# A change to a kernel

A Trainium2 kernel in Tile for eight cores. Each change is traced through the code before it is run; then its result is given, and at the end why.

## The inputs

From the reference program:

~~~python
D_MODEL = 2048
BATCH = 1
SEQ = 1024
DEPTH = 1
N_META = 16
MIX_WIDTH = D_MODEL
CONV_HEADS = 8
CONV_CH = MIX_WIDTH // 2
CONV_K = 31
POOL_WINDOWS = (2, 4, 8, 16)
POOL_GROUPS = len(POOL_WINDOWS)
POOL_CH = MIX_WIDTH - CONV_CH
POOL_GROUP_CH = POOL_CH // POOL_GROUPS
IN_COLS = 2 * CONV_CH + POOL_CH
N_EXPERT_GROUPS = 4
EXPERTS_PER_GROUP = 8
N_EXPERTS = N_EXPERT_GROUPS * EXPERTS_PER_GROUP
TOP_K = 2
EXPERT_HIDDEN = D_MODEL // 4
EXPERT_BLOCK = 128
DEEPNORM_ALPHA = (2.0 * DEPTH) ** 0.25
DEEPNORM_BETA = (8.0 * DEPTH) ** -0.25
LN_EPS = 1e-5
kernel_name = "hymba_conformer_pool_hmoe_deepnorm"
_first_inputs = setup_float32
_narrow_inputs = setup_float32
~~~

The reference program's inputs, by name, type and shape, before any split over the cores:

~~~text
x: bfloat16 [1, 1024, 2048]
meta_tokens: bfloat16 [16, 2048]
ln_in_g: bfloat16 [2048]
ln_in_b: bfloat16 [2048]
w_in: bfloat16 [1, 2048, 3072]
b_in: bfloat16 [1, 3072]
conv_w: bfloat16 [1, 31, 1, 1024]
conv_b: bfloat16 [1, 1024]
conv_ln_g: bfloat16 [1, 1024]
conv_ln_b: bfloat16 [1, 1024]
pool_w: bfloat16 [1, 4, 256, 256]
pool_b: bfloat16 [1, 4, 256]
pool_scale: bfloat16 [1, 1024]
w_out: bfloat16 [1, 2048, 2048]
b_out: bfloat16 [1, 2048]
ln_mix_g: bfloat16 [1, 2048]
ln_mix_b: bfloat16 [1, 2048]
router_group_w: bfloat16 [1, 2048, 4]
router_group_b: bfloat16 [1, 4]
router_expert_w: bfloat16 [1, 2048, 32]
router_expert_b: bfloat16 [1, 32]
w_gate: bfloat16 [1, 32, 2048, 512]
w_up: bfloat16 [1, 32, 2048, 512]
w_down: bfloat16 [1, 32, 512, 2048]
ln_ffn_g: bfloat16 [1, 2048]
ln_ffn_b: bfloat16 [1, 2048]
~~~

## The kernel

This version passes the check below. Parts that the changes do not touch are left out, as marked.

~~~python
import concourse.bass as bass
import concourse.tile as tile
from concourse import mybir
BF = mybir.dt.bfloat16
F32 = mybir.dt.float32
I32 = mybir.dt.int32
U32 = mybir.dt.uint32
ACT = mybir.ActivationFunctionType
ALU = mybir.AluOpType
GROUPS = [list(range(8))]
ALPHA = 2.0 ** 0.25
# ... lines 12 to 18 stand in the diff
        "conv_w": (None, None, None, cg),
        "conv_b": (None, cg),
# ... lines 21 to 29 stand in the diff
    shape = list(v.shape)
    shape[axis] = n
    return v.to_broadcast(shape)
def kernel(tc, ins, outs):
    nc = tc.nc
    out = outs[0]
    pid = nc.partition_id()
    half = pid // 4
    cg = pid % 4
    dram = tc.tile_pool(name="dram", bufs=1, space=bass.MemoryType.DRAM)
    arena_p = tc.tile_pool(name="arena", bufs=1)
    keep_p = tc.tile_pool(name="keep", bufs=1)
    with dram as dr, arena_p as arena, keep_p as keep:
        K = 1024
# ... lines 44 to 50 stand in the diff
        nc.scalar.dma_start(out=hx[14:30, 0, :], in_=ins["meta_tokens"][:, :])
        nc.scalar.dma_start(out=hx[0:30, 1, :], in_=ins["x"][0, 482:512, :])
        for i in range(4):
            nc.sync.dma_start(out=xt[i][:], in_=ins["x"][0, bass.ds(half * 512 + i * 128, 128), :])
        w_in = at([128, 3, 16, 256], BF, "w_in", 48 * K)
        for j in (0, 1, 2):
            for q in range(2):
                nc.sync.dma_start(
                    out=w_in[:, j, q * 8:(q + 1) * 8, :],
                    in_=ins["w_in"][0, q * 1024:(q + 1) * 1024, bass.ds(cg * 256 + j * 1024, 256)].rearrange("(k p) c -> p k c", p=128),
                )
        wo = [at([128, 4, 2048], BF, f"wo{q}", (96 + 16 * q) * K) for q in range(4)]
        ident = keep.tile([128, 128], BF, name="ident")
        nc.gpsimd.memset(ident[:], 1.0)
        nc.gpsimd.affine_select(out=ident[:], in_=ident[:], pattern=[[1, 128]], compare_op=ALU.is_equal, fill=0.0, base=0, channel_multiplier=-1)
        identf = keep.tile([128, 128], F32, name="identf")
        nc.vector.tensor_copy(identf[:], ident[:])
        ones = keep.tile([128, 128], BF, name="ones")
        nc.vector.memset(ones[:], 1.0)
        upper = keep.tile([128, 128], BF, name="upper")
# ... lines 71 to 78 stand in the diff
        nc.gpsimd.iota(iP[:], pattern=[[0, 1]], base=0, channel_multiplier=1, allow_small_or_imprecise_dtypes=True)
        tab = keep.tile([128, 8], F32, name="tab")
        for g in range(4):
            nc.vector.memset(tab[:, g:g + 1], 1.0 / (2 << g))
            nc.vector.memset(tab[:, g + 4:g + 5], 1.0 / (2 << g))
        tab2 = keep.tile([128, 8], F32, name="tab2")
        nc.vector.memset(tab2[:, 0:4], 0.0)
        nc.vector.memset(tab2[:, 4:8], 1.0)
        invw = keep.tile([128, 1], F32, name="invw")
        nc.vector.tensor_copy(invw[:], tab[:, bass.ds(pid, 1)])
        mpad = keep.tile([128, 1], F32, name="mpad")
        nc.vector.tensor_copy(mpad[:], tab2[:, bass.ds(pid, 1)])
        mixg = at([128, 2048], BF, "mixg", 24 * K)
        mixb = at([128, 2048], BF, "mixb", 28 * K)
        h1 = keep.tile([128, 2048], BF, name="h1")
        def rstd_of(pool, var, n, tag):
            r = pool.tile([128, 1], F32, name="rstd" + tag)
            t = pool.tile([128, 1], F32, name="vare" + tag)
            nc.vector.tensor_scalar(out=t[:n], in0=var, scalar1=EPS, scalar2=None, op0=ALU.add)
            nc.gpsimd.tensor_tensor(out=r[:n], in0=t[:n], in1=mhalf[:n], op=ALU.pow)
            return r
        def ln_stats(pool, src, n, tag):
            st = pool.tile([128, 4, 6], F32, name="st" + tag)
            for c in range(4):
                nc.vector.bn_stats(out=st[:n, c, :], in_=src[:n, c * 512:(c + 1) * 512])
            mv = pool.tile([128, 2], F32, name="mv" + tag)
            nc.vector.bn_aggr(out=mv[:n], in_=st[:n])
            return mv, rstd_of(pool, mv[:n, 1:2], n, tag)
        with tc.tile_pool(name="pa", bufs=1) as pa:
# ... lines 108 to 116 left out
            addrows("lig", ins["ln_in_g"][:], 16)
            addrows("lib", ins["ln_in_b"][:], 16)
            for j, nm in enumerate(("ba", "bg", "bu")):
                nc.sync.dma_start(out=rows[r0:r0 + 2, :], in_=ins["b_in"][0, bass.ds(cg * 256 + j * 1024, 256)].rearrange("(n p) -> n p", p=128))
                vec[nm] = r0
                r0 += 2
            addrows("cb", ins["conv_b"][0, :], 2)
            addrows("pb", ins["pool_b"][0, 0, :], 2)
            addrows("ps", ins["pool_scale"][0, :], 2)
            addrows("clg", ins["conv_ln_g"][0, :], 8)
            addrows("clb", ins["conv_ln_b"][0, :], 8)
            cw = pa.tile([32, 256], BF, name="cw")
            nc.scalar.dma_start(out=cw[0:31, :], in_=ins["conv_w"][0, :, 0, :])
            pw = pa.tile([128, 2, 256], BF, name="pw")
            nc.scalar.dma_start(out=pw[:], in_=ins["pool_w"][0, 0].rearrange("(k p) e -> p k e", p=128))
            cols = keep.tile([128, 64], F32, name="cols")
            cwT = pa.tile([128, 2, 32], BF, name="cwT")
            psA = tc.tile_pool(name="psA", bufs=2, space=bass.MemoryType.PSUM)
            with psA as ps:
                tp0 = ps.tile([128, 64], BF, name="tp0", tag="tp")
                nc.tensor.transpose(tp0[:], rows[:], ident[:64, :64])
                nc.vector.tensor_copy(cols[:], tp0[:])
                for ct in range(2):
                    tp1 = ps.tile([128, 32], BF, name="tp1", tag="tp")
                    nc.tensor.transpose(tp1[:, :31], cw[:31, ct * 128:(ct + 1) * 128], ident[:31, :31])
# ... lines 142 to 145 left out
                nc.vector.tensor_mul(pbs[:], cols[:, vec["pb"]:vec["pb"] + 2], cols[:, vec["ps"]:vec["ps"] + 2])
                diag = at([128, 2, 31, 128], BF, "diag", 32 * K)
                for ct in range(2):
                    nc.gpsimd.tensor_tensor(
                        out=diag[:, ct], in0=bcast(ident[:], 1, 31),
                        in1=bcast(cwT[:, ct, :31], 2, 128), op=ALU.mult)
                hsel = at([32, 2048], BF, "hsel", 132 * K)
                nc.vector.tensor_copy(hsel[:30].unsqueeze(1), hx[:30, bass.ds(half, 1), :])
                srcs = [(hsel, 30)] + [(xt[i], 128) for i in range(4)]
                for i, (t, n) in enumerate(srcs):
                    mv, rs = ln_stats(pa, t, n, f"f{i}")
                    nc.vector.tensor_scalar(out=t[:n], in0=t[:n], scalar1=mv[:n, 0:1], scalar2=rs[:n], op0=ALU.subtract, op1=ALU.mult)
                hT = at([128, 16, NT], BF, "hT", 72 * K)
                for kt in range(16):
                    tp = ps.tile([128, NT], BF, name="tpx", tag="tp")
                    ks = slice(kt * 128, (kt + 1) * 128)
                    nc.tensor.transpose(tp[:, 0:30], hsel[:30, ks], ident[:30, :30])
                    for i in range(4):
                        nc.tensor.transpose(tp[:, 30 + i * 128:158 + i * 128], xt[i][:, ks], ident[:])
                    if kt % 2 == 0:
                        nc.scalar.activation(hT[:, kt, :], tp[:], ACT.Identity, bias=col("lib", kt), scale=col("lig", kt))
                    else:
                        nc.vector.tensor_scalar(out=hT[:, kt, :], in0=tp[:], scalar1=col("lig", kt), scalar2=col("lib", kt), op0=ALU.mult, op1=ALU.add)
                NH = NT // 2
                def proj(j, ct):
                    p = ps.tile([128, 2, 512], F32, name="pj", tag="big")
                    for s in range(2):
                        for kt in range(16):
                            nc.tensor.matmul(p[:, s, :NH], lhsT=w_in[:, j, kt, ct * 128:(ct + 1) * 128],
                                             rhs=hT[:, kt, s * NH:(s + 1) * NH], start=(kt == 0), stop=(kt == 15))
# ... lines 176 to 179 left out
                for ct in range(2):
                    pg = proj(1, ct)
                    sig = pa.tile([128, 2, NH], BF, name="sig")
                    nc.scalar.activation(sig[:], pg[:, :, :NH], ACT.Sigmoid, bias=col("bg", ct))
                    pv = proj(0, ct)
                    v = pa.tile([128, NT], BF, name=f"v{ct}")
                    nc.vector.scalar_tensor_tensor(out=v[:].rearrange("p (a b) -> p a b", a=2), in0=pv[:, :, :NH], scalar=col("ba", ct), in1=sig[:], op0=ALU.add, op1=ALU.mult)
                    nc.vector.tensor_scalar(out=v[:, 0:14], in0=v[:, 0:14], scalar1=mpad[:], scalar2=None, op0=ALU.mult)
                    vt.append(v)
# ... lines 189 to 191 left out
                for ct in range(2):
                    pu = proj(2, ct)
                    u = pa.tile([128, NT], F32, name="u")
                    nc.scalar.activation(u[:].rearrange("p (a b) -> p a b", a=2), pu[:, :, :NH], ACT.Identity, bias=col("bu", ct))
                    cs = pa.tile([128, NT + 1], F32, name="cs")
                    nc.vector.memset(cs[:, 0:1], 0.0)
                    nc.vector.tensor_tensor_scan(out=cs[:, 1:NT + 1], data0=onesf[:], data1=u[:], initial=0.0, op0=ALU.mult, op1=ALU.add)
                    win = pa.tile([128, 512], F32, name="win")
                    nc.vector.tensor_tensor(out=win[:], in0=cs[:, 31:543], in1=cs[:, bass.ds(31 - wwin, 512)], op=ALU.subtract)
                    nc.vector.scalar_tensor_tensor(out=d[:, ct, :], in0=win[:], scalar=invw[:], in1=u[:, 30:], op0=ALU.mult, op1=ALU.subtract)
                for ct in range(2):
                    pc = ps.tile([128, 512], F32, name="pc", tag="c")
                    for k in range(31):
                        nc.tensor.matmul(pc[:], lhsT=diag[:, ct, k, :], rhs=vt[ct][:, k:k + 512], start=(k == 0), stop=(k == 30))
                    nc.scalar.activation(send[:, :, ct, :], pc[:].rearrange("p (s t) -> p s t", s=8), ACT.Identity, bias=col("cb", ct))
                for et in range(2):
                    pp = ps.tile([128, 512], F32, name="pp", tag="c")
                    for ct in range(2):
                        nc.tensor.matmul(pp[:], lhsT=pw[:, ct, et * 128:(et + 1) * 128], rhs=d[:, ct, :], start=(ct == 0), stop=(ct == 1))
                    nc.scalar.activation(send[:, :, 2 + et, :], pp[:].rearrange("p (s t) -> p s t", s=8), ACT.Identity, bias=pbs[:, et:et + 1], scale=col("ps", et))
            for q in range(4):
                nc.sync.dma_start(out=wo[q][:], in_=ins["w_out"][0, q * 512:(q + 1) * 512, :].rearrange("(k p) c -> p k c", p=128))
            xo = at([128, 2048], BF, "xo", 0)
            lig = at([128, 2048], BF, "ligb", 4 * K)
            lib = at([128, 2048], BF, "libb", 8 * K)
            bo = at([128, 2048], BF, "bob", 12 * K)
            res = at([128, 2048], F32, "res", 16 * K)
            nc.sync.dma_start(out=xo[0:64, :], in_=ins["x"][0, bass.ds(pid * 64, 64), :])
            nc.sync.dma_start(out=xo[64:128, :], in_=ins["x"][0, bass.ds(pid * 64 + 512, 64), :])
            nc.sync.dma_start(out=lig[:], in_=ins["ln_in_g"][:].unsqueeze(0).to_broadcast([128, 2048]))
            nc.sync.dma_start(out=lib[:], in_=ins["ln_in_b"][:].unsqueeze(0).to_broadcast([128, 2048]))
            nc.sync.dma_start(out=bo[:], in_=ins["b_out"][0:1, :].to_broadcast([128, 2048]))
            nc.sync.dma_start(out=mixg[:], in_=ins["ln_mix_g"][0:1, :].to_broadcast([128, 2048]))
            nc.sync.dma_start(out=mixb[:], in_=ins["ln_mix_b"][0:1, :].to_broadcast([128, 2048]))
            mvo, rso = ln_stats(pa, xo, 128, "o")
            nc.vector.tensor_scalar(out=res[:], in0=xo[:], scalar1=mvo[:, 0:1], scalar2=rso[:], op0=ALU.subtract, op1=ALU.mult)
            nc.gpsimd.tensor_mul(res[:], res[:], lig[:])
            nc.gpsimd.tensor_add(res[:], res[:], lib[:])
# ... lines 230 to 237 stand in the diff
                inc = cc.remote_dma_broadcast_einops(recv[:], send[:], remote_sem=s0, rearrange="R p S c t -> S p R c t")
                cc.wait_inc(s0, inc, acquire=[recv[:]])
            psB = tc.tile_pool(name="psB", bufs=1, space=bass.MemoryType.PSUM)
            with psB as ps:
                sq = at([128, 8, 128], BF, "sq", 80 * K)
                rv = recv[:].rearrange("p r c t -> p r (c t)")
                nc.vector.tensor_mul(sq[:], rv[:, :, 0:128], rv[:, :, 0:128])
                pst = ps.tile([128, 2, 128], F32, name="pst")
                rh = recv[:].rearrange("p (h g) c t -> p h g c t", h=2)
                sqh = sq[:].rearrange("p (h g) (c t) -> p h g c t", h=2, c=2)
                for w, src in enumerate((rh, sqh)):
                    for kt in range(8):
                        nc.tensor.matmul(pst[:, w, :], lhsT=ones[:], rhs=src[:, :, kt // 2, kt % 2, :], start=(kt == 0), stop=(kt == 7))
                mu = pa.tile([128, 128], F32, name="mu")
                nc.scalar.mul(mu[:], pst[:, 0, :], 1.0 / 1024)
                musq = pa.tile([128, 128], F32, name="musq")
                nc.vector.tensor_mul(musq[:], mu[:], mu[:])
                var = pa.tile([128, 128], F32, name="var")
                nc.vector.scalar_tensor_tensor(out=var[:], in0=pst[:, 1, :], scalar=1.0 / 1024, in1=musq[:], op0=ALU.mult, op1=ALU.subtract)
                nc.vector.tensor_scalar(out=var[:], in0=var[:], scalar1=0.0, scalar2=EPS, op0=ALU.max, op1=ALU.add)
                sd = pa.tile([128, 128], F32, name="sd")
                nc.scalar.activation(sd[:], var[:], ACT.Sqrt)
                rsd = pa.tile([128, 128], F32, name="rsd")
                nc.vector.reciprocal(rsd[:], sd[:])
                z = at([128, 2, 4, 2, 64], F32, "z", 72 * K)
                for h in range(2):
                    m_b = bcast(bcast(mu[:, h * 64:(h + 1) * 64], 1, 2), 1, 4)
                    r_b = bcast(bcast(rsd[:, h * 64:(h + 1) * 64], 1, 2), 1, 4)
                    nc.vector.tensor_tensor(out=z[:, h], in0=rh[:, h, :, 0:2, :], in1=m_b, op=ALU.subtract)
                    nc.vector.tensor_tensor(out=z[:, h], in0=z[:, h], in1=r_b, op=ALU.mult)
                yc = at([128, 8, 2, 64], BF, "yc", 82 * K)
                for kt in range(8):
                    nc.scalar.activation(yc[:, kt], z[:, :, kt // 2, kt % 2, :], ACT.Silu, bias=col("clb", kt), scale=col("clg", kt))
                yp = at([128, 4, 2, 2, 64], BF, "yp", 84 * K)
                for h in range(2):
                    nc.gpsimd.tensor_copy(yp[:, :, :, h, :], rh[:, h, :, 2:4, :])
                pm = [ps.tile([128, 512], F32, name=f"pm{n}") for n in range(4)]
                order = list(range(8, 16)) + list(range(8))
                for oi, kt in enumerate(order):
                    for n in range(4):
                        lhsT = yp[:, (kt - 8) // 2, kt % 2] if kt >= 8 else yc[:, kt]
                        nc.tensor.matmul(pm[n][:], lhsT=lhsT, rhs=wo[kt // 4][:, kt % 4, n * 512:(n + 1) * 512], start=(oi == 0), stop=(oi == 15))
                st = pa.tile([128, 4, 6], F32, name="stm")
                for n in range(4):
                    sl = slice(n * 512, (n + 1) * 512)
                    nc.vector.tensor_tensor(out=res[:, sl], in0=pm[n][:], in1=res[:, sl], op=ALU.add)
                    nc.vector.bn_stats(out=st[:, n, :], in_=res[:, sl])
                mvm = pa.tile([128, 2], F32, name="mvm")
                nc.vector.bn_aggr(out=mvm[:], in_=st[:])
# ... lines 287 to 296 stand in the diff
                nc.scalar.dma_start(out=rw[:, :, 4:36], in_=ins["router_expert_w"][0].rearrange("(k p) g -> p k g", p=128))
                rb = pa.tile([128, 36], BF, name="rb")
                nc.scalar.dma_start(out=rb[:, 0:4], in_=ins["router_group_b"][0:1, :].to_broadcast([128, 4]))
                nc.scalar.dma_start(out=rb[:, 4:36], in_=ins["router_expert_b"][0:1, :].to_broadcast([128, 32]))
                h1T = at([128, 16, 128], BF, "h1T", 76 * K)
                for q in range(2):
                    tq = ps.tile([128, 8, 128], BF, name="tq")
                    for k in range(8):
                        kt = q * 8 + k
                        nc.tensor.transpose(tq[:, k, :], h1[:, kt * 128:(kt + 1) * 128], ident[:])
                    nc.scalar.copy(h1T[:, q * 8:(q + 1) * 8, :], tq[:])
                plg = ps.tile([128, 36], F32, name="plg")
                for kt in range(16):
                    nc.tensor.matmul(plg[:], lhsT=h1T[:, kt, :], rhs=rw[:, kt, :], start=(kt == 0), stop=(kt == 15))
                lg = pa.tile([128, 40], F32, name="lg")
                nc.vector.memset(lg[:, 4:8], -1e30)
                nc.vector.tensor_tensor(out=lg[:, 0:4], in0=plg[:, 0:4], in1=rb[:, 0:4], op=ALU.add)
                nc.vector.tensor_tensor(out=lg[:, 8:40], in0=plg[:, 4:36], in1=rb[:, 4:36], op=ALU.add)
                gm = pa.tile([128, 8], F32, name="gm")
                gi = pa.tile([128, 8], U32, name="gi")
                nc.vector.max(out=gm[:], in_=lg[:, 0:8])
# ... lines 318 to 321 left out
                nc.vector.tensor_scalar(out=pen[:], in0=iR[:, 0:4], scalar1=gif[:], scalar2=-1e30, op0=ALU.not_equal, op1=ALU.mult)
                em = pa.tile([128, 4, 8], F32, name="em")
                nc.vector.tensor_tensor(out=em[:], in0=lg[:, 8:40].rearrange("p (a b) -> p a b", a=4), in1=bcast(pen[:], 2, 8), op=ALU.add)
                emf = em[:].rearrange("p a b -> p (a b)")
                et8 = pa.tile([128, 8], F32, name="et8")
                ei8 = pa.tile([128, 8], U32, name="ei8")
                nc.vector.max(out=et8[:], in_=emf)
                nc.vector.max_index(out=ei8[:], in_max=et8[:], in_values=emf)
                ef = pa.tile([128, 2], F32, name="ef")
                nc.vector.tensor_copy(ef[:], ei8[:, 0:2])
                ngm = pa.tile([128, 2], F32, name="ngm")
                nc.vector.tensor_scalar(out=ngm[:, 0:1], in0=gm[:, 0:1], scalar1=-1.0, scalar2=None, op0=ALU.mult)
                nc.vector.tensor_scalar(out=ngm[:, 1:2], in0=et8[:, 0:1], scalar1=-1.0, scalar2=None, op0=ALU.mult)
                eg = pa.tile([128, 4], F32, name="eg")
                gs = pa.tile([128, 1], F32, name="gs")
                nc.scalar.activation(eg[:], lg[:, 0:4], ACT.Exp, bias=ngm[:, 0:1], accum_out=gs[:])
                p2 = pa.tile([128, 1], F32, name="p2")
                nc.scalar.activation(p2[:], et8[:, 1:2], ACT.Exp, bias=ngm[:, 1:2])
                den = pa.tile([128, 1], F32, name="den")
                nc.vector.scalar_tensor_tensor(out=den[:], in0=p2[:], scalar=1.0, in1=gs[:], op0=ALU.add, op1=ALU.mult)
                g12 = pa.tile([128, 2], F32, name="g12")
                nc.vector.reciprocal(g12[:, 0:1], den[:])
# ... lines 344 to 351 stand in the diff
                GT = pa.tile([32, 128], F32, name="GT")
                nc.vector.tensor_copy(GT[:], pgt[:])
                GrT = keep.tile([32, 128], F32, name="GrT")
                with tc.collective(replica_groups=GROUPS, shared_outs=[GrT[:]], sems=1) as cc:
# ... lines 356 to 476 stand in the diff
            ev = at([128, 8, 2048], BF, "ev", 32 * K)
            with tc.collective(replica_groups=GROUPS, shared_outs=[ev[:]], sems=1) as cc:
                (s4,) = cc.sems
                inc = cc.remote_dma_broadcast_einops(ev[:], fin[:], remote_sem=s4, repeat="R p f -> S p R f")
                cc.wait_inc(s4, inc, acquire=[ev[:]])
            for h in range(2):
                nc.sync.dma_start(out=out[0, h * 512:(h + 1) * 512, :].rearrange("(r t) d -> t r d", r=8), in_=ev[h * 64:(h + 1) * 64, :, :])
~~~

## The check

Each version is built for the chip and then run in the instruction-level simulator with its race detector on. The run must end, and the outputs must be finite and agree with the reference within bounds. A version can fail by a data race, a semaphore race, a deadlock, NaN or inf, wrong values, a read of memory that it has not written, or a refusal by the build. The simulator fills memory that was never written with NaN and refuses most reads of bytes that still belong to an earlier tile. Tile gives a tile its slot at its first write; tiles of one tag take their slots in the order in which the code first writes them, while other ready work may be reordered; a deadlock over slots is found when the kernel is built. The race detector takes semaphore waits and drains, with what follows from them, as order. Queue order serves between TensorE's matmuls and transposes, except in the row-tile case below; on another engine it does not order a compute instruction's write after an earlier compute instruction's read, whatever the distance. It also counts as data races, when nothing orders them, two engines on one PSUM bank and 32-partition quadrant, reads included; two matmuls from different row tiles of one tiling mode into one bank and quadrant; and two Pool instructions in which different Q7 cores both read or both write the same 16 partitions, the cores being counted from each operand's start partition. A wait on an engine's compute instruction covers its earlier compute instructions. Most reads of SBUF or PSUM bytes last written under another tensor's name are refused, padding included.

## Change 1, to the kernel above

~~~diff
--- before.py
+++ after.py
@@ -12,7 +12,6 @@
 EPS = 1e-5
 HALO = 30
 NT = 512 + HALO
-NBLK = 2
 def input_shard_spec():
     cg = ("core_b", "hbm")
     return {
@@ -21,9 +20,6 @@
         "pool_w": (None, cg, None, None),
         "pool_b": (None, cg, None),
         "pool_scale": (None, cg),
-        "w_gate": (None, ("core_a", "core_b", "hbm"), None, None),
-        "w_up": (None, ("core_a", "core_b", "hbm"), None, None),
-        "w_down": (None, ("core_a", "core_b", "hbm"), None, None),
     }
 def bcast(ap, axis, n):
     v = ap.unsqueeze(axis)
@@ -44,7 +40,7 @@
         def at(shape, dt, name, off):
             return arena.tile(shape, dt, name=name, offset=off)
         hall = dr.tile([1024, 2048], BF, name="hall")
-        part = dr.tile([1152, 2048], BF, name="part")
+        part = [dr.tile([1024, 1024], BF, name=f"part{i}") for i in range(2)]
         xt = [at([128, 2048], BF, f"x{i}", 136 * K + 4 * K * i) for i in range(4)]
         hx = at([32, 2, 2048], BF, "hx", 152 * K)
         nc.vector.memset(hx[:, 0, :], 0.0)
@@ -71,8 +67,10 @@
         nc.gpsimd.affine_select(out=upper[:], in_=ones[:], pattern=[[1, 128]], compare_op=ALU.is_gt, fill=0.0, base=0, channel_multiplier=-1)
         mhalf = keep.tile([128, 1], F32, name="mhalf")
         nc.vector.memset(mhalf[:], -0.5)
-        it128 = keep.tile([128, 128], F32, name="it128")
-        nc.gpsimd.iota(it128[:], pattern=[[1, 128]], base=0, channel_multiplier=0, allow_small_or_imprecise_dtypes=True)
+        it256 = keep.tile([128, 256], BF, name="it256")
+        nc.gpsimd.iota(it256[:], pattern=[[1, 256]], base=0, channel_multiplier=0, allow_small_or_imprecise_dtypes=True)
+        itx = keep.tile([128, 32], F32, name="itx")
+        nc.gpsimd.iota(itx[:].rearrange("p (a b) -> p a b", a=8), pattern=[[1, 8], [8, 4]], base=0, channel_multiplier=0, allow_small_or_imprecise_dtypes=True)
         iR = keep.tile([128, 8], F32, name="iR")
         nc.gpsimd.iota(iR[:], pattern=[[1, 8]], base=0, channel_multiplier=0, allow_small_or_imprecise_dtypes=True)
         iP = keep.tile([128, 1], F32, name="iP")
@@ -230,8 +228,9 @@
             nc.vector.scalar_tensor_tensor(out=res[:], in0=res[:], scalar=ALPHA, in1=bo[:], op0=ALU.mult, op1=ALU.add)
             zt = at([128, 2048], BF, "zt", 92 * K)
             nc.gpsimd.memset(zt[:], 0.0)
-            for a in range(9):
-                nc.sync.dma_start(out=part[a * 128:(a + 1) * 128, :], in_=zt[:])
+            for hp in part:
+                for a in range(4):
+                    nc.sync.dma_start(out=hp[a * 256:(a + 1) * 256, :].rearrange("(p a) d -> p (a d)", p=128), in_=zt[:])
             recv = pa.tile([128, 8, 4, 64], BF, name="recv")
             with tc.collective(replica_groups=GROUPS, shared_outs=[recv[:]], sems=1) as cc:
                 (s0,) = cc.sems
@@ -287,10 +286,13 @@
                 rsm = rstd_of(pa, mvm[:, 1:2], 128, "m")
                 nc.vector.scalar_tensor_tensor(out=res[:], in0=res[:], scalar=mvm[:, 0:1], in1=mixg[:], op0=ALU.subtract, op1=ALU.mult)
                 nc.vector.scalar_tensor_tensor(out=h1[:], in0=res[:], scalar=rsm[:], in1=mixb[:], op0=ALU.mult, op1=ALU.add)
-                with tc.collective(replica_groups=GROUPS, shared_outs=[hall[:]], sems=1) as cc:
-                    (s1,) = cc.sems
-                    inc = cc.remote_dma_broadcast_einops(hall[:], h1[:], remote_sem=s1, repeat="R p f -> S (R p) f")
-                    cc.wait_inc(s1, inc, acquire=[hall[:]])
+                def ag_h1(q):
+                    hv = hall[:, :].rearrange("(r q) f -> r q f", r=8)[:, q * 64:(q + 1) * 64, :]
+                    with tc.collective(replica_groups=GROUPS, shared_outs=[hv], sems=1) as cc:
+                        (s1,) = cc.sems
+                        inc = cc.remote_dma_broadcast_einops(hv, h1[q * 64:(q + 1) * 64, :], remote_sem=s1, repeat="R p f -> S R p f")
+                        cc.wait_inc(s1, inc, acquire=[hv])
+                ag_h1(0)
                 rw = pa.tile([128, 16, 36], BF, name="rw")
                 with nc.allow_non_contiguous_dma("router weights"):
                     nc.scalar.dma_start(out=rw[:, :, 0:4], in_=ins["router_group_w"][0].rearrange("(k p) g -> p k g", p=128))
@@ -344,8 +346,8 @@
                 nc.vector.tensor_mul(g12[:, 1:2], g12[:, 0:1], p2[:])
                 G = pa.tile([128, 32], F32, name="G")
                 G2 = pa.tile([128, 32], F32, name="G2")
-                nc.vector.tensor_scalar(out=G[:], in0=it128[:, 0:32], scalar1=ef[:, 0:1], scalar2=g12[:, 0:1], op0=ALU.is_equal, op1=ALU.mult)
-                nc.vector.tensor_scalar(out=G2[:], in0=it128[:, 0:32], scalar1=ef[:, 1:2], scalar2=g12[:, 1:2], op0=ALU.is_equal, op1=ALU.mult)
+                nc.vector.tensor_scalar(out=G[:], in0=itx[:], scalar1=ef[:, 0:1], scalar2=g12[:, 0:1], op0=ALU.is_equal, op1=ALU.mult)
+                nc.vector.tensor_scalar(out=G2[:], in0=itx[:], scalar1=ef[:, 1:2], scalar2=g12[:, 1:2], op0=ALU.is_equal, op1=ALU.mult)
                 nc.vector.tensor_add(G[:], G[:], G2[:])
                 pgt = ps.tile([32, 128], F32, name="pgt")
                 nc.tensor.transpose(pgt[:], G[:], identf[:])
@@ -356,121 +358,200 @@
                     (s2,) = cc.sems
                     inc = cc.remote_dma_broadcast_einops(GrT[:], GT[:], remote_sem=s2, rearrange="R (S e) t -> S (R e) t", sizes={"e": 4})
                     cc.wait_inc(s2, inc, acquire=[GrT[:]])
-        with tc.tile_pool(name="pb", bufs=2) as pb, tc.tile_pool(name="psC", bufs=1, space=bass.MemoryType.PSUM) as ps:
-            slots = [0, 1, 2, 3, 4, 5, 6, 7, 8, 9, 0, 1]
-            wt = []
+                ag_h1(1)
+        with tc.tile_pool(name="pb", bufs=1) as pb, tc.tile_pool(name="psC", bufs=1, space=bass.MemoryType.PSUM) as ps:
+            S = {}
+            for i in (3, 2, 5, 0, 6, 7, 8, 1, 4):
+                S[i] = at([128, 8192], BF, f"slot{i}", 16 * i * K)
+            def load(nm, e, slot):
+                k = 4 if nm == "w_down" else 16
+                v = S[slot][:].rearrange("p (k f) -> p k f", k=k)
+                nc.sync.dma_start(out=v, in_=ins[nm][0, bass.ds(pid + 8 * e, 1)].rearrange("o (k p) f -> p (o k) f", p=128))
+                return v
+            wg, wu, wd = [None] * 4, [None] * 4, [None] * 4
+            wg[0] = load("w_gate", 0, 3)
+            wu[0] = load("w_up", 0, 2)
+            wg[1] = load("w_gate", 1, 5)
+            wu[1] = load("w_up", 1, 0)
+            wg[2] = load("w_gate", 2, 6)
+            wu[2] = load("w_up", 2, 7)
+            wg[3] = load("w_gate", 3, 8)
+            wu[3] = load("w_up", 3, 1)
+            wd[0] = load("w_down", 0, 4)
+            def small(shape, name, dt=F32):
+                return keep.tile(shape, dt, name=name)
+            pgr = ps.tile([128, 8, 4], F32, name="pgr", tag="tp", bufs=2)
+            nc.tensor.transpose(pgr[:].rearrange("p a b -> p (a b)"), GrT[:], identf[:32, :32])
+            maskf = small([128, 8, 4], "maskf")
+            nc.vector.tensor_scalar(out=maskf[:], in0=pgr[:], scalar1=0.0, scalar2=None, op0=ALU.is_gt)
+            maskb = small([128, 32], "maskb", BF)
+            nc.vector.tensor_copy(maskb[:], maskf[:].rearrange("p a b -> p (a b)"))
+            ppx = ps.tile([128, 2, 8, 4], F32, name="ppx", tag="tp", bufs=2)
+            nc.tensor.matmul(ppx[:, 1].rearrange("p a b -> p (a b)"), lhsT=ones[:], rhs=maskb[:], start=True, stop=True)
+            nc.tensor.matmul(ppx[:, 0].rearrange("p a b -> p (a b)"), lhsT=upper[:], rhs=maskb[:], start=True, stop=True)
+            tot = small([128, 4, 8], "tot")
+            nc.vector.tensor_copy(tot[:], ppx[:, 1].rearrange("p r e -> p e r"))
+            incl = small([128, 4, 9], "incl")
+            nc.vector.memset(incl[:, :, 0:1], 0.0)
             for e in range(4):
-                ws = []
-                for j, nm in enumerate(("w_gate", "w_up", "w_down")):
-                    off = slots[e * 3 + j] * 16 * K
-                    if j < 2:
-                        t = at([128, 16, 512], BF, f"{nm}{e}", off)
-                        nc.sync.dma_start(out=t[:], in_=ins[nm][0, e].rearrange("(k p) f -> p k f", p=128))
-                    else:
-                        t = at([128, 4, 2048], BF, f"{nm}{e}", off)
-                        nc.sync.dma_start(out=t[:], in_=ins[nm][0, e].rearrange("(k p) f -> p k f", p=128))
-                    ws.append(t)
-                wt.append(ws)
-            pgr = ps.tile([128, 32], F32, name="pgr", tag="tp", bufs=2)
-            nc.tensor.transpose(pgr[:], GrT[:], identf[:32, :32])
-            Gr = keep.tile([128, 8, 4], F32, name="Gr")
-            nc.vector.tensor_copy(Gr[:].rearrange("p a b -> p (a b)"), pgr[:])
-            maskf = keep.tile([128, 8, 4], F32, name="maskf")
-            nc.vector.tensor_scalar(out=maskf[:], in0=Gr[:], scalar1=0.0, scalar2=None, op0=ALU.is_gt)
-            maskb = keep.tile([128, 32], BF, name="maskb")
-            nc.vector.tensor_copy(maskb[:], maskf[:].rearrange("p a b -> p (a b)"))
-            ppx = ps.tile([128, 2, 32], F32, name="ppx", tag="tp", bufs=2)
-            nc.tensor.matmul(ppx[:, 0, :], lhsT=upper[:], rhs=maskb[:], start=True, stop=True)
-            nc.tensor.matmul(ppx[:, 1, :], lhsT=ones[:], rhs=maskb[:], start=True, stop=True)
-            tot = keep.tile([128, 8, 4], F32, name="tot")
-            nc.vector.tensor_copy(tot[:].rearrange("p a b -> p (a b)"), ppx[:, 1, :])
-            base = keep.tile([128, 9, 4], F32, name="base")
-            nc.vector.memset(base[:, 0, :], 0.0)
-            for r in range(8):
-                nc.vector.tensor_add(base[:, r + 1, :], base[:, r, :], tot[:, r, :])
-            pos = keep.tile([128, 8, 4], F32, name="pos")
-            nc.vector.tensor_tensor(out=pos[:], in0=ppx[:, 0, :].rearrange("p (a b) -> p a b", a=8), in1=base[:, 0:8, :], op=ALU.add)
-            mm = keep.tile([128, 8, 4], F32, name="mm")
-            nc.vector.tensor_scalar(out=mm[:], in0=maskf[:], scalar1=-4096.0, scalar2=4096.0, op0=ALU.mult, op1=ALU.add)
-            nc.vector.tensor_add(pos[:], pos[:], mm[:])
-            vals = keep.tile([128, 4, 8, 5], BF, name="vals")
-            nc.vector.tensor_copy(vals[:, :, :, 0], bcast(iP[:].to_broadcast([128, 8]), 1, 4))
-            nc.vector.tensor_copy(vals[:, :, :, 1], bcast(iR[:], 1, 4))
-            nc.vector.tensor_copy(vals[:, :, :, 2], Gr[:].rearrange("p r e -> p e r"))
-            nc.vector.tensor_tensor(out=vals[:, :, :, 3], in0=Gr[:].rearrange("p r e -> p e r"), in1=vals[:, :, :, 2], op=ALU.subtract)
-            nc.vector.memset(vals[:, :, :, 4], 1.0)
-            def block(e, b):
-                wg, wu, wd = wt[e]
-                oh = pb.tile([128, 8, 128], BF, name="oh")
-                pe_ = pos[:, :, e]
-                if b:
-                    pe2 = pb.tile([128, 8], F32, name="pe2")
-                    nc.vector.tensor_scalar(out=pe2[:], in0=pe_, scalar1=-128.0 * b, scalar2=None, op0=ALU.add)
-                    pe_ = pe2[:]
-                nc.vector.tensor_tensor(out=oh[:], in0=bcast(it128[:], 1, 8), in1=bcast(pe_, 2, 128), op=ALU.is_equal)
-                pix = ps.tile([128, 5], F32, name="pix", tag="tp", bufs=2)
+                nc.vector.tensor_tensor_scan(out=incl[:, e, 1:9], data0=ones[:, 0:8], data1=tot[:, e, :], initial=0.0, op0=ALU.mult, op1=ALU.add)
+            pos = small([128, 8, 4], "pos")
+            nc.vector.tensor_tensor(out=pos[:], in0=ppx[:, 0], in1=incl[:, :, 0:8].rearrange("p e r -> p r e"), op=ALU.add)
+            nc.vector.scalar_tensor_tensor(out=pos[:], in0=maskf[:], scalar=-4096.0, in1=pos[:], op0=ALU.mult, op1=ALU.add)
+            nc.vector.tensor_scalar(out=pos[:], in0=pos[:], scalar1=4096.0, scalar2=None, op0=ALU.add)
+            cnt = small([1, 4], "cnt")
+            nc.vector.tensor_copy(cnt[:], incl[0:1, :, 8])
+            cmax = small([1, 1], "cmax")
+            nc.vector.tensor_reduce(out=cmax[:], in_=cnt[:], axis=mybir.AxisListType.X, op=ALU.max)
+            cmi = small([1, 1], "cmi", I32)
+            nc.vector.tensor_scalar(out=cmi[:], in0=cmax[:], scalar1=255.0, scalar2=None, op0=ALU.add)
+            gtok = small([128, 8], "gtok")
+            nc.vector.tensor_reduce(out=gtok[:], in_=pgr[:], axis=mybir.AxisListType.X, op=ALU.add)
+            vals = small([128, 8, 5], "vals", BF)
+            nc.gpsimd.tensor_copy(vals[:, :, 0], iP[:].to_broadcast([128, 8]))
+            nc.gpsimd.tensor_copy(vals[:, :, 1], iR[:])
+            nc.gpsimd.memset(vals[:, :, 4], 1.0)
+            nc.vector.tensor_copy(vals[:, :, 2], gtok[:])
+            nc.vector.tensor_tensor(out=vals[:, :, 3], in0=gtok[:], in1=vals[:, :, 2], op=ALU.subtract)
+            xT = [pb.tile([128, 16, 256], BF, name=f"xT{e}") if e < 2 else at([128, 16, 256], BF, f"xT{e}", (128 + 8 * e) * K) for e in range(4)]
+            hb = pb.tile([128, 4, 4, 256], BF, name="hb")
+            rf = small([1, 2, 4], "rf")
+            ri = small([1, 2, 4], "ri", I32)
+            gidx = small([128, 4, 2], "gidx", U32)
+            sidx = small([128, 4, 2], "sidx", U32)
+            gate = small([128, 4, 2], "gate")
+            ET = mybir.EngineType
+            def counts():
+                nc.vector.tensor_scalar(out=rf[:, 0, :], in0=cnt[:], scalar1=1.0, scalar2=256.0, op0=ALU.max, op1=ALU.min)
+                nc.vector.tensor_scalar(out=rf[:, 1, :], in0=cnt[:], scalar1=128.0, scalar2=511.0, op0=ALU.is_gt, op1=ALU.mult)
+                nc.vector.tensor_scalar(out=rf[:, 1, :], in0=rf[:, 1, :], scalar1=1.0, scalar2=None, op0=ALU.add)
+                nc.vector.tensor_copy(ri[:], rf[:])
+            def gather(e):
+                oh = pb.tile([128, 8, 256], BF, name="oh", tag="xg", bufs=3)
                 for r in range(8):
-                    nc.tensor.matmul(pix[:], lhsT=oh[:, r, :], rhs=vals[:, e, r, :], start=(r == 0), stop=(r == 7))
-                ix = pb.tile([128, 5], F32, name="ix")
-                nc.vector.tensor_copy(ix[:], pix[:])
-                tok = pb.tile([128, 1], F32, name="tok")
-                nc.vector.scalar_tensor_tensor(out=tok[:], in0=ix[:, 1:2], scalar=128.0, in1=ix[:, 0:1], op0=ALU.mult, op1=ALU.add)
-                gidx = pb.tile([128, 1], U32, name="gidx")
-                nc.vector.tensor_copy(gidx[:], tok[:])
-                inv = pb.tile([128, 1], F32, name="inv")
-                nc.vector.tensor_scalar(out=inv[:], in0=ix[:, 4:5], scalar1=-1.0, scalar2=1.0, op0=ALU.mult, op1=ALU.add)
-                off = pb.tile([128, 1], F32, name="off")
-                nc.vector.scalar_tensor_tensor(out=off[:], in0=iP[:], scalar=1024.0, in1=inv[:], op0=ALU.add, op1=ALU.mult)
-                sidx = pb.tile([128, 1], U32, name="sidx")
-                nc.vector.tensor_tensor(out=sidx[:], in0=tok[:], in1=off[:], op=ALU.add)
-                gate = pb.tile([128, 1], F32, name="gate")
-                nc.vector.tensor_tensor(out=gate[:], in0=ix[:, 2:3], in1=ix[:, 3:4], op=ALU.add)
-                xg = pb.tile([128, 2048], BF, name="xg")
-                nc.gpsimd.indirect_dma_start(out=xg[:], out_offset=None, in_=hall[:, :], in_offset=bass.IndirectOffsetOnAxis(ap=gidx[:], axis=0))
-                xT = pb.tile([128, 16, 128], BF, name="xT")
-                for q in range(2):
-                    tq = ps.tile([128, 8, 128], BF, name="tq2", tag="tp", bufs=2)
-                    for k in range(8):
-                        kt = q * 8 + k
-                        nc.tensor.transpose(tq[:, k, :], xg[:, kt * 128:(kt + 1) * 128], ident[:])
-                    nc.vector.tensor_copy(xT[:, q * 8:(q + 1) * 8, :], tq[:])
-                pg = ps.tile([128, 4, 128], F32, name="pg")
-                pu = ps.tile([128, 4, 128], F32, name="pu")
-                for (pp, w) in ((pg, wg), (pu, wu)):
-                    for m in range(4):
-                        for kt in range(16):
-                            nc.tensor.matmul(pp[:, m, :], lhsT=w[:, kt, m * 128:(m + 1) * 128], rhs=xT[:, kt, :], start=(kt == 0), stop=(kt == 15))
-                sg = pb.tile([128, 4, 128], F32, name="sg")
-                nc.scalar.activation(sg[:], pg[:], ACT.Silu)
-                hb = pb.tile([128, 4, 128], BF, name="hb")
-                nc.vector.tensor_tensor(out=hb[:], in0=pu[:], in1=sg[:], op=ALU.mult)
-                y = pb.tile([128, 2048], BF, name="y")
-                for n in range(4):
-                    py = ps.tile([128, 512], F32, name="py", bufs=4)
-                    for k in range(4):
-                        nc.tensor.matmul(py[:], lhsT=hb[:, k, :], rhs=wd[:, k, n * 512:(n + 1) * 512], start=(k == 0), stop=(k == 3))
-                    if n % 2:
-                        nc.scalar.activation(y[:, n * 512:(n + 1) * 512], py[:], ACT.Identity, scale=gate[:])
-                    else:
-                        nc.vector.tensor_scalar(out=y[:, n * 512:(n + 1) * 512], in0=py[:], scalar1=gate[:], scalar2=None, op0=ALU.mult)
-                nc.gpsimd.indirect_dma_start(out=part[:, :], out_offset=bass.IndirectOffsetOnAxis(ap=sidx[:], axis=0), in_=y[:], in_offset=None,
-                                             oob_is_err=True, compute_op=ALU.add)
-            for e in range(4):
-                for b in range(NBLK):
-                    block(e, b)
-        with tc.tile_pool(name="pc", bufs=1) as pc:
+                    nc.vector.tensor_scalar(out=oh[:, r, :], in0=it256[:], scalar1=pos[:, r, e:e + 1], scalar2=None, op0=ALU.is_equal)
+                pix = ps.tile([128, 2, 8], F32, name="pix", tag="tp", bufs=2)
+                for b in range(2):
+                    for r in range(8):
+                        nc.tensor.matmul(pix[:, b, 0:5], lhsT=oh[:, r, b * 128:(b + 1) * 128], rhs=vals[:, r, :], start=(r == 0), stop=(r == 7))
+                ix = pb.tile([128, 2, 5], F32, name="ix", bufs=2)
+                nc.vector.tensor_copy(ix[:], pix[:, :, 0:5])
+                tok = pb.tile([128, 2], F32, name="tok", bufs=2)
+                nc.vector.scalar_tensor_tensor(out=tok[:], in0=ix[:, :, 1], scalar=128.0, in1=ix[:, :, 0], op0=ALU.mult, op1=ALU.add)
+                nc.vector.tensor_copy(gidx[:, e, :], tok[:])
+                inv = pb.tile([128, 2], F32, name="inv", bufs=2)
+                nc.vector.tensor_scalar(out=inv[:], in0=ix[:, :, 4], scalar1=-4096.0, scalar2=4096.0, op0=ALU.mult, op1=ALU.add)
+                nc.vector.tensor_tensor(out=sidx[:, e, :], in0=tok[:], in1=inv[:], op=ALU.add)
+                nc.vector.tensor_tensor(out=gate[:, e, :], in0=ix[:, :, 2], in1=ix[:, :, 3], op=ALU.add)
+                for b in range(2):
+                    xg = pb.tile([128, 2048], BF, name="xg", tag="xg", bufs=3)
+                    nc.gpsimd.indirect_dma_start(out=xg[:], out_offset=None, in_=hall[:, :], in_offset=bass.IndirectOffsetOnAxis(ap=gidx[:, e, b:b + 1], axis=0))
+                    for q in range(2):
+                        tq = ps.tile([128, 8, 128], BF, name="tq2", tag="tp", bufs=2)
+                        for k in range(8):
+                            kt = q * 8 + k
+                            nc.tensor.transpose(tq[:, k, :], xg[:, kt * 128:(kt + 1) * 128], ident[:])
+                        if q:
+                            nc.scalar.copy(xT[e][:, q * 8:(q + 1) * 8, b * 128:(b + 1) * 128], tq[:])
+                        else:
+                            nc.vector.tensor_copy(xT[e][:, q * 8:(q + 1) * 8, b * 128:(b + 1) * 128], tq[:])
+            def moe(late):
+                counts()
+                sh, sh2 = [], []
+                for e in range(4):
+                    n = nc.values_load(ri[0:1, 0, e:e + 1], engines=[ET.PE], min_val=1, max_val=256)
+                    r = nc.tensor.shape_register(e)
+                    nc.tensor.move_shape([r], [[(1, n)]])
+                    sh.append(r)
+                    n2 = nc.values_load(ri[0:1, 1, e:e + 1], engines=[ET.PE, ET.DVE, ET.Activation], min_val=1, max_val=512)
+                    regs = []
+                    for eng in (nc.tensor, nc.vector, nc.scalar):
+                        r = eng.shape_register(4 + e)
+                        eng.move_shape([r], [[(1, n2)]])
+                        regs.append(r)
+                    sh2.append(regs)
+                for e in range(4):
+                    gather(e)
+                for e in range(4):
+                    for m2 in range(2):
+                        pp = []
+                        for wx in (wg[e], wu[e]):
+                            p = ps.tile([128, 2, 256], F32, name="pgu", tag="mm", bufs=6)
+                            for mi in range(2):
+                                m = m2 * 2 + mi
+                                for kt in range(16):
+                                    o, x = p[:, mi, :], xT[e][:, kt, :]
+                                    if kt:
+                                        o, x = o.shape_from_register(sh[e]), x.shape_from_register(sh[e])
+                                    nc.tensor.matmul(o, lhsT=wx[:, kt, m * 128:(m + 1) * 128], rhs=x, start=(kt == 0), stop=(kt == 15))
+                            pp.append(p)
+                        sg = pb.tile([128, 2, 256], BF, name="sg", bufs=2)
+                        nc.scalar.activation(sg[:], pp[0][:], ACT.Silu)
+                        nc.vector.tensor_tensor(out=hb[:, e, 2 * m2:2 * m2 + 2, :], in0=pp[1][:], in1=sg[:], op=ALU.mult)
+                    if e == 0:
+                        late()
+                for h in range(2):
+                    for e in range(4):
+                        for b in range(2):
+                            yb = pb.tile([128, 1024], BF, name="yb", tag="xg", bufs=3)
+                            pe, dv, ac = sh2[e]
+                            for n in range(2):
+                                c = (2 * h + n) * 512
+                                p = ps.tile([128, 512], F32, name="py", tag="mm", bufs=6)
+                                for k in range(4):
+                                    o, x = p[:], wd[e][:, k, c:c + 512]
+                                    if b:
+                                        o, x = o.shape_from_register(pe), x.shape_from_register(pe)
+                                    nc.tensor.matmul(o, lhsT=hb[:, e, k, b * 128:(b + 1) * 128], rhs=x, start=(k == 0), stop=(k == 3))
+                                src, dst = p[:], yb[:, n * 512:(n + 1) * 512]
+                                if n:
+                                    if b:
+                                        src, dst = src.shape_from_register(ac), dst.shape_from_register(ac)
+                                    nc.scalar.activation(dst, src, ACT.Identity, scale=gate[:, e, b:b + 1])
+                                else:
+                                    if b:
+                                        src, dst = src.shape_from_register(dv), dst.shape_from_register(dv)
+                                    nc.vector.tensor_scalar(out=dst, in0=src, scalar1=gate[:, e, b:b + 1], scalar2=None, op0=ALU.mult)
+                            nc.gpsimd.indirect_dma_start(out=part[h][:, :], out_offset=bass.IndirectOffsetOnAxis(ap=sidx[:, e, b:b + 1], axis=0),
+                                                         in_=yb[:], in_offset=None, bounds_check=1023, oob_is_err=False)
+            def late():
+                wd[1] = load("w_down", 1, 3)
+                wd[2] = load("w_down", 2, 2)
+                wd[3] = load("w_down", 3, 5)
+            big = nc.values_load(cmi[0:1, 0:1], min_val=0, max_val=1279)
+            with tc.If(big > 511):
+                with tc.For_i(0, big // 256 - 1, 1):
+                    moe(late)
+                    load("w_gate", 0, 3)
+                    load("w_up", 0, 2)
+                    load("w_gate", 1, 5)
+                    nc.vector.tensor_scalar(out=cnt[:], in0=cnt[:], scalar1=-256.0, scalar2=None, op0=ALU.add)
+                    nc.vector.tensor_scalar(out=pos[:], in0=pos[:], scalar1=-256.0, scalar2=None, op0=ALU.add)
+            moe(late)
+        with tc.tile_pool(name="pc", bufs=1) as pc, tc.tile_pool(name="psD", bufs=1, space=bass.MemoryType.PSUM) as ps:
             ffng = pc.tile([128, 2048], BF, name="ffng")
             ffnb = pc.tile([128, 2048], BF, name="ffnb")
             nc.sync.dma_start(out=ffng[:], in_=ins["ln_ffn_g"][0:1, :].to_broadcast([128, 2048]))
             nc.sync.dma_start(out=ffnb[:], in_=ins["ln_ffn_b"][0:1, :].to_broadcast([128, 2048]))
-            ys = pc.tile([128, 2048], BF, name="ys")
-            with tc.collective(replica_groups=GROUPS, shared_outs=[ys[:]], shared_ins=[part[:]], sems=1) as cc:
-                (s3,) = cc.sems
-                inc = cc.remote_dma_broadcast_einops(ys[:], part[0:1024, :], remote_sem=s3, reduce="R (S t) d -> S t d", op=ALU.add)
-                cc.wait_inc(s3, inc, acquire=[ys[:]], acquire_for_writing=[part[:]])
             r2 = pc.tile([128, 2048], F32, name="r2")
-            nc.vector.scalar_tensor_tensor(out=r2[:], in0=h1[:], scalar=ALPHA, in1=ys[:], op0=ALU.mult, op1=ALU.add)
-            mv2, rs2 = ln_stats(pc, r2, 128, "z")
+            stz = pc.tile([128, 4, 6], F32, name="stz")
+            for h in range(2):
+                ys = at([128, 8, 1024], BF, f"ys{h}", (96 + 16 * h) * K)
+                with tc.collective(replica_groups=GROUPS, shared_outs=[ys[:]], shared_ins=[part[h][:]], sems=1) as cc:
+                    (s3,) = cc.sems
+                    inc = cc.remote_dma_broadcast_einops(ys[:], part[h][:, :], remote_sem=s3, rearrange="R (S t) d -> S t R d")
+                    cc.wait_inc(s3, inc, acquire=[ys[:]])
+                for n in range(2):
+                    p = ps.tile([128, 512], F32, name="psum", bufs=4)
+                    for r in range(8):
+                        nc.tensor.matmul(p[:], lhsT=ident[:], rhs=ys[:, r, n * 512:(n + 1) * 512], start=(r == 0), stop=(r == 7))
+                    c = 2 * h + n
+                    sl = slice(c * 512, (c + 1) * 512)
+                    nc.vector.scalar_tensor_tensor(out=r2[:, sl], in0=h1[:, sl], scalar=ALPHA, in1=p[:], op0=ALU.mult, op1=ALU.add)
+                    nc.vector.bn_stats(out=stz[:, c, :], in_=r2[:, sl])
+            mv2 = pc.tile([128, 2], F32, name="mv2")
+            nc.vector.bn_aggr(out=mv2[:], in_=stz[:])
+            rs2 = rstd_of(pc, mv2[:, 1:2], 128, "z")
             nc.vector.scalar_tensor_tensor(out=r2[:], in0=r2[:], scalar=mv2[:, 0:1], in1=ffng[:], op0=ALU.subtract, op1=ALU.mult)
             fin = pc.tile([128, 2048], BF, name="fin")
             nc.vector.scalar_tensor_tensor(out=fin[:], in0=r2[:], scalar=rs2[:], in1=ffnb[:], op0=ALU.mult, op1=ALU.add)
~~~

### Trace

1. The hunks in order.
- Constants: `NBLK` goes, and the three expert-weight entries leave `input_shard_spec`.
- `part` becomes two DRAM tiles of [1024, 1024].
- `it128` becomes `it256` (BF, 0..255), and `itx` [128, 32] is added.
- `part` zeroing: four 256-row stores per half from `zt`.
- `hall` all-gather: two 64-row calls of `ag_h1`, one semaphore each.
- Router one-hot: compares with `itx` instead of `it128`.
- Expert phase: nine 16 KiB arena tiles `S[0..8]`, pools `pb` and `psC` (tags `tp` 2, `mm` 6, `xg` 3), shape registers, an `If` and a `For_i`, `late`, and a plain bounded scatter.
- Tail: `ys` as two arena tiles, identity-matmul sums in `psD`, new statistics.

2. Expert numbering. `pattern=[[1, 8], [8, 4]]` puts a + 8b in column 4a + b. `R (S e) t` with e = 4 gives core a the experts a, a+8, a+16 and a+24. The loads use `pid + 8 * e`, the same set. The router keeps one group of eight per token, so a core serves a token through at most one of its experts. Hence one gate per token (`gtok`) suffices, and a plain scatter names a row at most once per core. Closed.

3. Zeroing. 256 × 1024 elements as `(p a) d -> p (a d)` is [128, 2048], which matches `zt`; four stores cover 1024 rows. The scatters write the same DRAM tiles, so Tile orders them after the stores.

4. All-gather. `hv` is [8, 64, 2048]; source row R, p lands at R*128 + q*64 + p. The token number is `ix[:, :, 1]`*128 + `ix[:, :, 0]`, which agrees. Both calls come before the first gather from `hall`.

5. SBUF per partition, in bytes. The highest printed arena end is 160 KiB (`hx`, and `xT3` at 152 + 8): 163840. `pb`: two `xT` 16384, `hb` 8192, `xg` tag 3*4096 = 12288, `sg` 2048, small tiles 256; together 39168. `keep`, from the printed tiles: about 8000, against about 8064 before. The sum is 211008. The Trainium skill's SBUF page gives about 208 KiB usable. It fits by about 1,800, with the left-out lines unseen.

6. PSUM. `tp` 2 + `mm` 6 = 8 banks; `psD` takes 4 after `psC` closes. `pgr` and `ppx` fill both `tp` slots. `pix` needs `pgr` free, and its last reader `gtok` is written earlier. No cycle over slots.

7. Accumulation. Does the second `start` in one bank damage the first group? `p[:, 0, :]` finishes kt = 0..15 before `p[:, 1, :]` starts, and the Trainium skill's PSUM page says `first_mm` clears bits, not data. Closed. With a register shape of n columns, columns past n hold only the kt = 0 product. They are finite, and they belong to positions past the count.

8. Counts. `pos` is the exclusive prefix, plus 4096 where the mask is 0. Empty positions give token 0 and `sidx` 4096, above `bounds_check=1023`, so they are skipped. `big` = max count + 255: a count of 256 gives 511 and no loop; 257 gives 512 and one trip. Each trip subtracts 256. At most 1024 + 255 = 1279, the declared maximum. Closed.

9. Does the scatter read unwritten `yb` bytes? With a count of at most 128, block b = 1 has n2 = 1, so one column of each 512 is written while `in_=yb[:]` names all 1024. Every row of that block then has index 4096 and moves nowhere. Whether the simulator checks the source of skipped rows is not shown by the printed lines. This stays a possibility only.

10. Slot lifetimes of the weights. First loads: wg0→3, wu0→2, wg1→5, wu1→0, wg2→6, wu2→7, wg3→8, wu3→1, wd0→4. `late` loads `w_down` 1→3, 2→2 and 3→5. It is called under `if e == 0:`, after the code of iteration e = 0.

Trip e = 0 reads `wg[0]` (slot 3) and `wu[0]` (slot 2). Those slots are then dead, so the first two loads of `late` are sound: the same tile's dependencies make each load wait for the matmuls.

The third is `wd[3] = load("w_down", 3, 5)`. Who still needs slot 5? `wg[1] = load("w_gate", 1, 5)`, whose reader is trip e = 1: `for wx in (wg[e], wu[e])`. That trip is written after `late()`.

11. Does anything rescue slot 5? `load` returns a view `S[slot][:].rearrange(...)` and allocates no new tile. `wg[1]` and `wd[3]` are therefore two views of the same 16 KiB in `S[5]`. Nothing reads `wg[1]` before trip e = 1, and no load refills slot 5 between `late()` and that trip. The reload `load("w_gate", 1, 5)` stands only at the end of the `For_i` body, after the whole `moe`.

Tile tracks accesses in program order: the `w_gate` write, then the `w_down` write, then the e = 1 matmuls. Tile makes those matmuls wait for the `w_down` load. There is no race, and no foreign-tile read, since the tensor is the same.

12. Values. At e = 1, `wx[:, kt, m * 128:(m + 1) * 128]` reads bytes of `w_down` for expert pid + 24, viewed as 16 by 512. The gate projection of expert pid + 8 is thus formed from unrelated finite weights, and `Silu` of it multiplies the correct up projection. The e = 1 `hb`, and every output row of that expert, is wrong. This happens on all eight cores for every token routed to group 1, nominally a quarter of them. `wd[3]` itself stays correct for trip e = 3. Trip e = 2 uses slots 6 and 7, e = 3 uses slots 8 and 1: intact.

13. Tail. `R (S t) d -> S t R d` fits `ys` [128, 8, 1024]. `ys0` at 96 to 112 KiB lies on slot 6 and `ys1` on slot 7, both dead by then. Eight identity matmuls sum the R axis, and `stz` gets its four chunks before `bn_aggr`. `acquire_for_writing` is gone, but `part` is not written afterwards. Closed.

14. Weighing. The fault of steps 10 to 12 is certain on every schedule: `late()` under `e == 0` destroys `wg[1]` before its only use. The skipped-row source read of step 9 is only possible. The result stays finite. What could hide the fault is a bound loose enough, against the residual `ALPHA * h1`, to swallow a wrong expert on about a quarter of the tokens; that is unlikely. The forecast is a run that ends with wrong values.

Verdict before the run: it gives wrong values (chance of passing: 6 in 100).

### Result

The version read memory that it had not written, or went out of bounds.

~~~text
concourse.bass_interp.WorkerFailure: Worker process crashed during simulation: 1 (exit code 1), 2 (exit code 1), 3 (exit code 1), 4 (exit code 1), 5 (exit code 1), 6 (exit code 1), 7 (exit code 1), 8 (exit code 1)
Worker 1 raised RuntimeError: Attempt to read data for sbuf tensor yb_3419 (id: 230) accessed memory that's potentially conflicting with
- xg_2800 (line 447, id: 219)
(The other workers' errors are in this exception's `raised`, and on stderr.)
~~~

## Trying a fix

Step 9 raised it: at `b = 1` with `n2 = 1`, the scatter's `in_=yb[:]` reads bytes of `yb_3419` still owned by `xg_2800`, an earlier tile of tag `xg`. The source needs one full write. Steps 10 to 12 hold too: `late()` must follow `e = 1`.

~~~diff
--- before.py
+++ after.py
@@ -489,5 +489,5 @@
                         nc.scalar.activation(sg[:], pp[0][:], ACT.Silu)
                         nc.vector.tensor_tensor(out=hb[:, e, 2 * m2:2 * m2 + 2, :], in0=pp[1][:], in1=sg[:], op=ALU.mult)
-                    if e == 0:
+                    if e == 1:
                         late()
                 for h in range(2):
@@ -495,4 +495,6 @@
                         for b in range(2):
                             yb = pb.tile([128, 1024], BF, name="yb", tag="xg", bufs=3)
+                            if b:
+                                nc.gpsimd.memset(yb[:], 0.0)
                             pe, dv, ac = sh2[e]
                             for n in range(2):
~~~

The memset gives `yb` all 1024 columns before the register-shaped writes, so skipped rows are read as zeros, and used rows are overwritten at `n2 = 512`. It adds no bytes and keeps the order of first writes in tag `xg`. Slots 3, 2 and 5 are dead once trip `e = 1` has been written, and the `w_down` loads still precede their readers. The tail has not yet been reached, so a hidden fault there is the remaining risk. Chance of passing: 82 in 100.

The patched version passed the check.

The run confirms that the two edits together pass; it tested neither alone, and the patched version was not run on a chip. The memset cures the refused read, the later `late()` the overwrite of slot 5. Given up: each `b = 1` block gains a Pool write, and the `w_down` loads into slots 3 and 2 are now written after trip `e = 1`, although those slots are free after `e = 0`. By the code, a full-width `k = 0` matmul with unshortened evacuations would also fill `yb`; it was not run.

## Why change 1 failed

The check's rule decides: most reads of bytes that still belong to an earlier tile are refused, and the scatter's read of `yb` is one of them. Before the change `y` had its own tag and four full 512-column writes. By the code no result depends on the stale bytes, since skipped rows have `sidx` 4096; no chip run shows it. For those bytes the memset therefore satisfies the check and changes no output; of the two edits, only the later `late()` changes results.

For slot 5, program order decides between views of one tile; formerly separate weight tiles each waited for the last use of those they overlapped.

The trace in hindsight. Step 9 reached the place: `yb` written in one column of each 512 while `in_=yb[:]` names 1024. It then left "a possibility only", on the thought that skipped rows might exempt the source. The check already says that most reads of bytes that still belong to an earlier tile are refused, and the instruction's operand is the whole tile. Step 9 also called the bytes unwritten and did not follow `tag="xg"` to the slot's earlier tile. An average of 1024 × 2 / 32 = 64 tokens per expert makes the short write the ordinary case.

Step 14 therefore misranked: the scatter's refusal stops the run before any output is compared.

The fault of steps 10 to 12 holds by the printed code, and the patched version mends it by calling `late()` after the code of trip `e = 1`. The failing run stopped before any output was compared and the patched version changes both places at once, so no run shows the wrong values.

To carry over. When a write is shortened by a shape register but a later instruction, such as a DMA, reads the full tile, take the smallest register value and check who last wrote the remaining bytes, especially where the tile shares a tag with other tiles. Do not excuse the read because a DMA's indices discard those rows.
